# A change to a kernel

A Trainium2 kernel in raw Bass. Each change is traced through the code before it is run; then its result is given, and at the end why.

## The inputs

From the reference program:

~~~python
D_MODEL = 1024
BATCH = 1
SEQ = 256
DEPTH = 2
N_MIXERS = 2
N_HEADS = 16
HEAD_DIM = D_MODEL // N_HEADS
Q_BLOCK = 128
CONV_WIDTH = 3
D_FF = 4 * D_MODEL
PLE_DIM = 256
N_ATTN = (DEPTH + 1) // 2
N_CONV = DEPTH // 2
RMS_EPS = 1e-6
NEG_INF = -1e30
CHUNK = 64
N_A_LAYERS = DEPTH // 2
N_B_LAYERS = DEPTH - N_A_LAYERS
RWKV_HEAD = 64
RWKV_HEADS = D_MODEL // RWKV_HEAD
DECAY_LORA = 64
A_LORA = 64
GATE_LORA = 160
LNX_EPS = 64e-5
DA_HEAD_DIM = 64
DA_HEADS = D_MODEL // (2 * DA_HEAD_DIM)
DA_V_DIM = 2 * DA_HEAD_DIM
ROPE_DIM = DA_HEAD_DIM // 4
ROPE_THETA = 500000.0
SUBLN_EPS = 1e-5
D_FF_2 = ((8 * D_MODEL + 3 * 256 - 1) // (3 * 256)) * 256
NORM_EPS = 1e-6
_drawn_inputs = setup_inputs
def setup_inputs(seed=0):
    out = dict(first_inputs(seed))
    for name, value in second_inputs(seed + 1).items():
        if name != "x":
            out[name + "_2"] = value
    return out
def setup_inputs(seed=0):
    import zlib
    import numpy as np
    out = dict(_drawn_inputs(seed))
    spreads = {}
    factors = {'g_mix_2': 6.025,
     'g_ffn_2': 40.462,
     'rw_w1_2': 24.266,
     'rw_w2_2': 23.449,
     'rw_a0_2': 6.699,
     'rw_k_k_2': 123.078,
     'rw_k_a_2': 4.032,
     'rw_lnx_w_2': 200.0,
     'rw_lnx_b_2': 200.0,
     'kv_g_2': 200.0,
     'k_norm_g_2': 200.0,
     'da_q_norm_g_2': 200.0,
     'da_lam_q1_2': 4.24,
     'da_lam_k1_2': 3.249,
     'da_lam_q2_2': 46.01,
     'da_lam_k2_2': 8.0,
     'da_subln_g_2': 200.0,
     'rw_w0_2': 3.651}
    for name, (base, spread) in spreads.items():
        noise = np.random.default_rng([zlib.crc32(name.encode()), seed]).standard_normal(out[name].shape)
        drawn = base * np.exp(spread * noise) if base else spread * noise
        out[name] = __import__('jax').numpy.asarray(drawn.astype(out[name].dtype))
    for name, factor in factors.items():
        out[name] = (out[name] * factor).astype(out[name].dtype)
    return out
~~~

## The kernel

This version passes the check below. Parts that the changes do not touch are left out, as marked.

~~~python
import concourse.bass as bass
from concourse import mybir
import math
import numpy as np
F32 = mybir.dt.float32
F32R = mybir.dt.float32r
ALU = mybir.AluOpType
ACT = mybir.ActivationFunctionType
AX = mybir.AxisListType
D = 1024
S = 256
NH = 16
# ... lines 13 to 17 left out
C_I64 = 192
# ... lines 19 to 21 left out
C_BD = 1152
# ... lines 23 to 29 left out
def constant_array():
    c = np.zeros((128, C_N), np.float32)
# ... lines 32 to 37 left out
    c[:, C_I64:C_I64 + 64] = r6 == q6
# ... lines 39 to 45 left out
    c[:, C_BD:C_BD + 128] = same
    c[:, C_CM:C_CM + 128] = np.where(q > r, np.float32(NEG), 0)
    c[:, C_DM:C_DM + 128] = np.where((q // 64) > (r // 64), np.float32(NEG), 0)
    c[:, C_TRI:C_TRI + 128] = r <= q
    c[:, C_ONE:C_ONE + 128] = 1.0
    inv = np.power(np.float32(500000.0), -np.arange(0, 16, 2, dtype=np.float32) / np.float32(16))
    ang = np.arange(256, dtype=np.float32)[:, None] * inv[None, :].astype(np.float32)
    c[:, C_COS:C_COS + 16] = np.cos(ang).reshape(2, 128, 8).transpose(1, 0, 2).reshape(128, 16)
    c[:, C_SIN:C_SIN + 16] = np.sin(ang).reshape(2, 128, 8).transpose(1, 0, 2).reshape(128, 16)
# ... lines 55 to 65 stand in the diff
    "weights_pool": "wa0 first mc md rg",
    "conv_act": "cn cg zc zh",
    "conv_dve": "zp c3 zb cl",
    "inputs_act": "kn ts lf sig pp rn gf gg vna mh ht shsq",
    "inputs_dve": "bo ka kk0 mix mixd mixl mixw mk nat ns one rkm tk vnd xg",
}
SHARED = {name: group for group, names in GROUPS.items() for name in names.split()}
class Signals:
# ... lines 74 to 77 left out
        if self.nc is not None and name not in self.sems:
            self.sems[name] = self.nc.alloc_semaphore("s_" + name)
        return self.sems.get(name)
    def step(self, name, key, by):
# ... lines 82 to 85 left out
    def inc(self, name, *key):
        return self.step(name, key, 1)
    def dma(self, name, *key):
        return self.step(name, key, 16)
    def at(self, name, *key):
        return self.sem(name), self.table[(name,) + key] if self.nc is not None else 1
# ... lines 92 to 94 left out
    def wait_ge(self, sem, value):
        if sem is not None and self.past.get(sem.name, 0) < value:
            self.past[sem.name] = value
            self.e.wait_ge(sem, value)
# ... lines 99 to 225 left out
    def add(self, src, cols=D, gain=None, whole=False):
# ... lines 227 to 239 left out
class Memory:
    def __init__(self, nc):
# ... lines 242 to 245 left out
        self.PS = nc.alloc_psum_tensor("PS", [128, 4096], F32)
# ... lines 247 to 252 left out
        self.CC = self.sb("CC", [128, C_N])
# ... lines 254 to 295 left out
        self.RN, self.KK, self.KN = ar("RN", 5, [128, 2, D]), ar("KK", 6, [128, 2, D]), ar("KN", 12, [128, 2, D])
        self.TS, self.SG, self.AG = ar("TS", 7, [128, 2, D]), ar("SGR", 7, [128, 2, D]), ar("AGR", 8, [128, 2, D])
        self.PI, self.PP, self.PX = ar("PI", 11, [128, 2, D]), ar("PP", 13, [128, 2, D]), ar("PX", 0, [128, 2, D])
        self.TT, self.VN, self.GG = ar("TT", 7, [128, 2, D]), ar("VN", 2, [128, 2, D]), ar("GGR", 3, [128, 2, D])
        self.NS, self.BO, self.PE = sm(320, 32), sm(352, 32), sm(384, 32)
        self.lanes = [self.lane(s) for s in range(4)]
# ... lines 302 to 311 left out
    def at(self, name, where, shape, dt=F32):
        return self.nc.alloc_sbuf_tensor_at(name, shape, dt, offset=where)
# ... lines 314 to 322 left out
    def small(self, lo, n=1):
        return self.SM[:, lo:lo + n]
    def bank(self, b, lo=0, hi=512, p0=0, p1=128):
        return self.PS[p0:p1, b * 512 + lo:b * 512 + hi]
# ... lines 327 to 330 left out
    def lane(self, s):
        z = Lane()
        sl = [(0, 1), (11, 13), (4, 7), (9, 10)][s]
        def cut(name, j, extra, shape):
            return self.ar(f"{name}_{s}", sl[j], shape, F32, extra)
        z.T4 = cut("T4", 0, 0, [128, 2, 4, 128])
        z.LG = cut("LG", 0, 4096, [128, 2, 2, 128])
        z.MG = cut("MG", 0, 6144, [128, 2, 2, 128])
        z.XX = cut("XX", 1, 0, [128, 2, 2, 64])
# ... lines 340 to 348 stand in the diff
        z.bk, z.s = (b0, b0 + 1), s
        z.two = self.pair(b0).rearrange("p (b x) -> p b x", b=2)
        return z
def half(x):
    return slice(64 * x, 64 * x + 64)
QUADS = [(m, c, h) for m in range(2) for c in range(2) for h in range(2)]
HALVES = (slice(0, 4), slice(4, 8))
ATTN_BLOCKS = ((0, 128), (128, 384))
def tokens(m):
    return slice(128 * m, 128 * m + 128)
def tensor_program(e, M, U, sg):
    inc, at = sg.inc, sg.at
    w = Waits(e)
    bank, CC, ID, ONES, SW = M.bank, M.CC, M.ID, M.ONES, M.SW
    XS0, XS1 = M.XS
    def mm(o, l, r, start, stop):
        return e.matmul(o, l, r, start=start, stop=stop, skip_group_check=True)
    def tr(o, x):
        return e.transpose(o, x, ID)
    def busy(n, b, c=C_LV, width=512):
        for _ in range(n):
            mm(bank(b, 0, width), ID, CC[:, c:c + width], True, True)
# ... lines 371 to 380 left out
    def across(i, xs, k, m, banks, start, stop):
        h, l = split(i)
        for n in range(2):
            c = slice(n * 512, n * 512 + 512)
# ... lines 385 to 416 left out
    def enter(s, u, tb, banks, own, between=None):
# ... lines 418 to 482 left out
    mm(bank(6, 128, 256, 0, 16), M.FL[:, 16:32], CC[:, C_TRI:C_TRI + 128], False, True).then_inc(*inc("gate", 1))
# ... lines 484 to 486 left out
    def attention(a, QT, KT, V, uv, uo):
# ... lines 488 to 509 left out
        for s in range(12):
# ... lines 511 to 520 left out
            if s < 8:
# ... lines 522 to 525 left out
                for qb, (c0, c1) in enumerate(ATTN_BLOCKS):
                    for hl in range(2):
                        t = mm(bank(hl, c0, c1), QT[half(hl), s, tokens(qb)], KT[half(hl), s, 0:c1 - c0], True, True)
                        if qb:
                            t.then_inc(*inc("scores", a, s, hl))
# ... lines 531 to 768 left out
    def ob(z, b, lo, n, h):
        return bank(z.bk[b], lo, lo + n, 64 * h, 64 * h + 64)
    NAT = (M.KK, M.RN, M.AG, M.KN)
    def natural(x, p, m, c, h):
        return x[half(c), m, p * 128 + 64 * h:p * 128 + 64 * h + 64]
    def lane_turn(p, z):
        for m in range(2):
            if p < 4:
                w.wait_ge(*(at("gg", 0), at("gg", 1), at("vna"), at("vnd"))[z.s])
            else:
                w.wait_ge(*at("yd" if m else "ya", p - 4))
            for x, src in enumerate(NAT):
                t = tr(bank(z.bk[m], x * 128, x * 128 + 128), src[:, m, p * 128:p * 128 + 128])
            t.then_inc(*inc("t4p", p, m))
    def lane_gram(p, z):
        T4 = z.T4
        for m in range(2):
            w.wait_ge(*at("t4", p, m))
# ... lines 787 to 791 left out
    def lane_gram2(p, z):
        T4 = z.T4
        w.wait_ge(*at("xm", p))
        for m, c, h in QUADS:
            t = mm(ob(z, h, m * 128, 128, c).rearrange("p (x t) -> p x t", x=2), T4[half(h), m, 3, half(c)], T4[half(h), m, 0:2, half(c)], True, True)
        t.then_inc(*inc("gram", p, 1))
    def lane_flip(p, z, n):
        if n == 0:
            w.wait_ge(*at("mg", p))
        w.wait_ge(*at("xx", p, n))
        for m in range(2):
            t = tr(bank(z.bk[0], m * 128, m * 128 + 128), z.XX[:, m, :, :].rearrange("p b j -> p (b j)"))
        t.then_inc(*inc("xflip", p, n))
    def lane_below(p, z, n):
        w.wait_ge(*at("xt", p, n))
        for m, c, h in QUADS:
            t = mm(ob(z, c, m * 64, 64, h), z.LG[half(c), h, m, 0:64], z.XX[half(c), m, h, :], True, True)
        t.then_inc(*inc("below", p, n))
    def lane_grow(p, z, n):
        w.wait_ge(*at("z", p, n))
        if n < 4:
            for m, c, h in QUADS:
                t = mm(ob(z, h, m * 64, 64, c), z.XT[half(h), m, c, :], z.Z[half(h), c, m, :], True, True)
        else:
            for m, c, h in QUADS:
                t = mm(ob(z, m, c * 32, 32, h), z.Z[half(h), c, m, :], z.XT[half(h), m, c, 32:64], True, True)
        t.then_inc(*inc("grown", p, n))
    def lane_input(p, z):
        w.wait_ge(*at("xt5", p, 1))
        w.wait_ge(*at("vna"))
        w.wait_ge(*at("vnd"))
        for m, c, h in QUADS:
            t = mm(ob(z, c, m * 64, 64, h), z.MG[half(c), h, m, 0:64], natural(M.VN, p, m, c, h), True, True)
        t.then_inc(*inc("input", p))
    def lane_solved(p, z):
        w.wait_ge(*at("am", p))
        w.wait_ge(*at(f"acols{z.s}", p))
        for m, c, h in QUADS:
            t = mm(ob(z, h, m * 128, 128, c), z.XT[half(h), m, c, :], z.AM[half(h), c, m, :], True, True)
        t.then_inc(*inc("solved", p))
    def lane_mix(p, z):
        w.wait_ge(*at("wz", p))
        w.wait_ge(*at("lb", p))
        for m, c, h in QUADS:
# ... lines 836 to 870 stand in the diff
            for p, z in lanes:
                lane_flip(p, z, n)
            for p, z in lanes:
# ... lines 874 to 889 stand in the diff
        w.wait_ge(*at("yd" if m else "ya", 6))
        for k in range(4):
            t = tr(bank(m, k * 128, k * 128 + 128), M.RN[:, m, tokens(k)])
        t.then_inc(*inc("yturned", m))
    def quarter(d):
        w.wait_ge(*at("yg", d))
        for m in range(2):
            for k in range(2):
                t = tr(bank(d, m * 256 + k * 128, m * 256 + k * 128 + 128), M.RN[:, m, d * 256 + k * 128:d * 256 + k * 128 + 128])
        t.then_inc(*inc("yturned", d))
    w.wait_ge(*at("ya", 5))
    w.wait_ge(*at("yd", 5))
# ... lines 902 to 904 left out
    w.wait_ge(*at("ya", 7))
# ... lines 906 to 919 left out
    def ffn(i, s):
# ... lines 921 to 931 left out
        for g in range(1, 6):
# ... lines 933 to 944 left out
            else:
                w.wait_ge(*at("hl", s, g - 1))
            columns(None, range(u, u + nd), M.HX[(g - 1) % 2], range(nd), (4, 5, 6, 7), g == 1, False)
        u = U[f"fd{i}5"]
        w.wait_ge(*at("hl", s, 5))
# ... lines 950 to 978 left out
def scalar_program(e, M, U, sg):
    inc, at = sg.inc, sg.at
    w = Waits(e)
    bank, pair, blocks4, small = M.bank, M.pair, M.blocks4, M.small
# ... lines 983 to 986 left out
    def copy(o, x, **kw):
        return e.activation(o, x, ACT.Copy, **kw)
# ... lines 989 to 992 left out
    def round_unit(i):
# ... lines 994 to 1001 left out
        if i in U.tails:
            o, x = M.SW[i % NSPLIT].rearrange("p (k n) -> p k n", k=4), t[:, 0:640].rearrange("p (k n) -> p k n", k=4)
            copy(o[:, :, 0:128], x[:, :, 0:128])
            copy(o[:, :, 128:256].rearrange("p k (r n) -> p k r n", r=4),
                 x[:, :, 128:160].unsqueeze(2).to_broadcast([128, 4, 4, 32])).then_inc(*inc("hi", i))
        elif i in U.whole:
            copy(M.SW[i % NSPLIT][:, 0:cols], t[:, 0:cols]).then_inc(*inc("hi", i))
        else:
            sc = M.GT[:, g:g + 1] if g is not None and g != "f" else 1.0
            copy(M.SH[i % NSPLIT][:, 0:cols], t[:, 0:cols], scale=sc).then_inc(*inc("hi", i))
# ... lines 1012 to 1014 left out
    def split_x(s, m, banks, o=XH0):
        for n, b in enumerate(banks):
            w.wait_ge(*at("turned", s, m, n))
            copy(o[:, HALVES[n], tokens(m)], bank(b).rearrange("p (b t) -> p b t", b=4)).then_inc(*inc("xh", s, m, n))
# ... lines 1019 to 1035 left out
    copy(M.FT[:, :], bank(4, 0, 256, 0, 16)).then_inc(*inc("ft"))
# ... lines 1037 to 1040 left out
    act(M.FE, M.FE, ACT.Ln, bias=1.0).then_inc(*inc("lnf"))
# ... lines 1042 to 1045 left out
    def exps(a, j):
        for hl in range(2):
            h = 2 * j + hl
            w.wait_ge(*at("top", a, j, hl))
# ... lines 1050 to 1054 left out
    def flip(a, x):
        w.wait_ge(*at("flipped", a, x))
        copy(M.AB[a == "da"][6 + x % 4][:, :], bank(2, 0, 384)).then_inc(*inc("pta", a, x))
    def values(a, V):
        for m in range(2):
            w.wait_ge(*U.result(at, a + "v", m))
            copy(V[:, m, 0:512], bank(4 + 2 * m), scale=small(500 + m)).then_inc(*inc("va", a, m))
    for s, n in enumerate((28, 29, 30, 30, 31, 32, 33, 34, 34, 35, 35)):
        if s >= 3:
            w.wait_ge(*at("pv", "a0", s - 3))
            copy(XH0[:, s - 3, :], bank(3, 0, 256)).then_inc(*inc("oh", "a0", s - 3))
# ... lines 1066 to 1080 left out
    def mlp(i, s, before, banks, P, u):
# ... lines 1082 to 1090 left out
        for g, n in ((1, 19), (2, 35), (3, 51)):
            rounded(u + n)
            for z in range(2):
# ... lines 1094 to 1096 left out
                copy(M.HX[g % 2][0][:, HALVES[z], :], M.HU[:, HALVES[z], :]).then_inc(*inc("hh", s, g, z))
# ... lines 1098 to 1109 left out
    def gate(i, s, P, m):
        w.wait_ge(*U.result(at, s, m))
        w.wait_ge(*at("rt", s))
        for n in range(2):
            act(M.SG_[i][:, m, n * 512:n * 512 + 512], bank(P + 2 * m + n), ACT.Sigmoid, scale=small(500 + m)).then_inc(*inc("sg", s, m, n))
# ... lines 1115 to 1133 left out
    for m in range(2):
        w.wait_ge(*U.result(at, "cv", m))
        w.wait_ge(*at("pw", "cv", 0))
        copy(M.CN[:, m, :], pair(4 + 2 * m), scale=M.S2[:, m:m + 1]).then_inc(*inc("cn", m))
    for m in range(2):
        rounded(122 + m)
        w.wait_ge(*at("cturned", m))
        copy(M.CG[:, :, tokens(m)], pair(4 + 2 * m).rearrange("p (b t) -> p b t", b=8)).then_inc(*inc("cg", m))
    for j in range(8):
# ... lines 1143 to 1145 left out
        copy(M.ZC[:, j, :], M.ZP[:, j, :], scale=small(224 + j)).then_inc(*inc("zc", j))
    for y in range(4):
        bs = slice(2 * y, 2 * y + 2)
        w.wait_ge(*at("zb", y))
        copy(XH1[:, bs, :], M.ZB[:, bs, :]).then_inc(*inc("zh", y))
# ... lines 1151 to 1157 left out
    def shifted(m):
        for n in range(2):
            w.wait_ge(*at("shifted", m, n))
            copy(M.HT[:, HALVES[n], 1 + 128 * m:129 + 128 * m], bank(4 + 2 * m + n).rearrange("p (b t) -> p b t", b=4)).then_inc(*inc("ht", m, n))
# ... lines 1162 to 1171 left out
    def mixed(i, xh):
        for g in range(2):
            w.wait_ge(*at("mix", i, g))
            copy(xh[:, HALVES[g], :], M.XI[:, HALVES[g], :]).then_inc(*inc("mh", i, g))
# ... lines 1176 to 1178 left out
    for m in range(2):
        w.wait_ge(*U.result(at, "rk", m))
        copy(M.KN[:, m, :], pair(2 * m)).then_inc(*inc("kn", m))
    for m in range(2):
        w.wait_ge(*at("kk0", m))
        act(M.TS[:, m, :], M.KK[:, m, :], ACT.Square).then_inc(*inc("ts", m))
# ... lines 1185 to 1187 left out
    copy(M.LFA[64:128, :], bank(5, 0, 256, 64, 128)).then_inc(*inc("lf", 1))
# ... lines 1189 to 1201 left out
    act(M.PI[:, :, :], ps2, ACT.Exp, scale=EM05)
    act(M.PP[:, :, :], ps2, ACT.Exp, scale=-EM05).then_inc(*inc("pp"))
    rounded(237)
    w.wait_ge(*at("tk"))
    for m in range(2):
        w.wait_ge(*U.result(at, "rr", m))
        copy(M.RN[:, m, :], pair(2 * m)).then_inc(*inc("rn", m))
# ... lines 1209 to 1213 left out
    for m in range(2):
        w.wait_ge(*U.result(at, "g2", m))
        copy(M.GG[:, m, :], pair(4 + 2 * m)).then_inc(*inc("gg", m))
    rounded(249)
    w.wait_ge(*U.result(at, "rv", 0))
    copy(M.VN[:, 0, :], pair(0)).then_inc(*inc("vna"))
    def lane_turned(p, z):
        for m in range(2):
            w.wait_ge(*at("t4p", p, m))
            copy(z.T4[:, m, :, :].rearrange("p x t -> p (x t)"), bank(z.bk[m])).then_inc(*inc("t4", p, m))
    def lane_flip(p, z, n):
        w.wait_ge(*at("xflip", p, n))
        copy(z.XT[:, :, :, :].rearrange("p m c i -> p (m c i)"), bank(z.bk[0], 0, 256)).then_inc(*inc("xt", p, n))
    def lane_grown(p, z):
        w.wait_ge(*at("grown", p, 4))
        for hl in range(2):
            r = slice(64 * hl, 64 * hl + 32)
            copy(z.XT[r, :, :, 32:64], z.two[:, :, 0:64][r].rearrange("p m (c i) -> p m c i", c=2)).then_inc(*inc("xt5", p, hl))
    def lane_input(p, z):
        w.wait_ge(*at("input", p))
        copy(z.AM[:, :, :, 64:128], z.two[:, :, 0:128].rearrange("p c (m x) -> p c m x", m=2)).then_inc(*inc("am", p))
# ... lines 1235 to 1270 stand in the diff
    finish(2)
    finish(3)
    for d in (2, 3):
        rounded(248 + 2 * d)
        w.wait_ge(*at("yturned", d))
        copy(XH0[:, 2 * d:2 * d + 2, :].rearrange("p b (m t) -> p b m t", m=2), bank(d).rearrange("p (m b t) -> p b m t", m=2, b=2)).then_inc(*inc("yh", d))
    def ffn(i, s, u):
        for m in range(2):
# ... lines 1279 to 1284 left out
        for m in range(2):
            w.wait_ge(*U.result(at, s, m))
            act(M.RF[i][:, m, :], bank(2 + 2 * m), ACT.Silu, scale=small(500 + m)).then_inc(*inc("rf", s, m))
# ... lines 1288 to 1290 left out
        for g in range(1, 6):
# ... lines 1292 to 1296 left out
            copy(M.HX[g % 2][0][:, 0:nb, :], M.HU[:, 0:nb, :]).then_inc(*inc("hh", s, g))
# ... lines 1298 to 1306 left out
    for g, s, qk, b0, n in ((0, "da", M.QK, 4, 336), (1, "dq", M.QK2, 0, 344)):
        rounded(n)
        for m in range(2):
# ... lines 1310 to 1312 left out
            act(M.QS[:, m, :], pair(b0 + 2 * m), ACT.Square, scale=small(500 + m)).then_inc(*inc("qs", g, m))
            copy(qk[:, m, :], pair(b0 + 2 * m), scale=small(500 + m)).then_inc(*inc("qk", g, m))
    w.wait_ge(*at("gain2"))
    for g, dt, n in ((0, M.KT2, (344, 345)), (1, M.QT2, (348, 348))):
        for m in range(2):
            rounded(n[m])
            w.wait_ge(*at("qturned", g, m))
            copy(dt[:, :, tokens(m)], pair(2 * m).rearrange("p (b t) -> p b t", b=8), scale=M.GT[:, 81 + g:82 + g]).then_inc(*inc("dt", g, m))
    preload(ACT.Exp)
    for s, n in enumerate((349, 350, 351, 351, 352, 353, 354, 355, 355, 356, 356, 356)):
        if s >= 4:
            w.wait_ge(*at("on", s - 4))
            copy(XH0[:, s - 4, :], M.ON[:, :]).then_inc(*inc("oh", "da", s - 4))
# ... lines 1326 to 1340 left out
def vector_program(e, M, U, sg):
    inc, at = sg.inc, sg.at
    w = Waits(e)
    bank, pair, blocks4, small, CC = M.bank, M.pair, M.blocks4, M.small, M.CC
    XH0, XL0 = M.XS[0]
    done = [0]
    def tt(o, x, y, op):
        return e.tensor_tensor(o, x, y, op)
    def ts(o, x, a, op, b=None, op2=None):
        return e.tensor_scalar(o, x, a, b, op) if op2 is None else e.tensor_scalar(o, x, a, b, op, op2)
    def stt(o, x, a, y, op, op2):
        return e.scalar_tensor_tensor(o, x, a, y, op, op2)
# ... lines 1353 to 1359 left out
    def low(i):
# ... lines 1361 to 1365 left out
        else:
            stt(l[:, c], t[:, c], M.GT[:, g:g + 1], h[:, c].bitcast(F32), ALU.mult, ALU.subtract).then_inc(*inc("lo", i))
# ... lines 1368 to 1371 left out
    def mean_square(s):
        w.wait_ge(*at("sq", s))
        ts(M.RT, M.RT, 1.0 / D, ALU.mult, 1e-6, ALU.add).then_inc(*inc("rs", s))
    def spread_scale(s, b):
        w.wait_ge(*at("rt", s))
        for m in range(2):
            ts(M.DG[:, m, :], M.ID, small(500 + m), ALU.mult).then_inc(*inc("dg", s, m))
# ... lines 1379 to 1382 left out
    ts(M.GT[:, 82:83], M.GT[:, 82:83], 0.125, ALU.mult).then_inc(*inc("gain2"))
# ... lines 1384 to 1392 left out
    tt(wf, wf, M.GT[:, 0:8].unsqueeze(2).to_broadcast([128, 8, 16]), ALU.mult).then_inc(*inc("ff"))
# ... lines 1394 to 1397 left out
    def scaled_by_rows(name, o, b0, last, scale):
        w.wait_ge(*at("sbt", "a0"))
        for z in range(2):
            w.wait_ge(*at("used", last))
            stt(o[:, HALVES[z], :], blocks4(b0 + 2 * z), scale, M.SBT[:, :].unsqueeze(1).to_broadcast([128, 4, S]), ALU.mult, ALU.mult).then_inc(*inc(name, z))
# ... lines 1403 to 1407 left out
    for m in range(2):
        stt(FL[:, m * 16:m * 16 + 16], bank(5, m * 16, m * 16 + 16), small(500 + m), M.BFO, ALU.mult, ALU.add).then_inc(*inc("gates", m))
    w.wait_ge(*at("gates", 1))
    ts(FE, FL, -1.0, ALU.mult).then_inc(*inc("gates", 2))
    w.wait_ge(*at("gates", 2))
    tt(FE, FE, FL, ALU.min).then_inc(*inc("gates", 3))
    ts(FN, FL, 0.0, ALU.min).then_inc(*inc("gates", 4))
# ... lines 1415 to 1419 left out
    ts(M.CF[:, :], bank(6, 0, 256, 0, 16), -1.0, ALU.mult).then_inc(*inc("gates", 6))
# ... lines 1421 to 1431 left out
    ts(M.NLAM, LM[:, 5:6], LAM_INIT, ALU.subtract).then_inc(*inc("lam", 5))
    lows(27)
    def top(a, j):
        diff = a == "da"
        w.wait_ge(*(at("md") if diff else at("mc", 0 if j < 2 else 1)))
        for hl in range(2):
# ... lines 1438 to 1442 left out
            w.wait_ge(*at("scores", a, j, hl))
            for qb, (c0, c1) in enumerate(ATTN_BLOCKS):
                t = e.tensor_tensor_reduce(E[:, c0:c1], bank(hl, c0, c1), mask[:, c0:c1], -1.0, 3.0e38, ALU.add, ALU.min, small(2 * h + qb))
            t.then_inc(*inc("top", a, j, hl))
    def weights(a, j):
# ... lines 1448 to 1452 left out
        ts(small(96 + 2 * j, 2), small(66 + 4 * j, 2), M.NLAM, ALU.mult).then_inc(*inc("nl", j))
# ... lines 1454 to 1459 left out
    def values(a, V):
        for m in range(2):
            w.wait_ge(*U.result(at, a + "v", m))
            ts(V[:, m, 512:1024], bank(5 + 2 * m), small(500 + m), ALU.mult).then_inc(*inc("vd", a, m))
# ... lines 1464 to 1478 left out
    def root(s, m, by=None):
        q = M.RQ[:, m:m + 1]
        c0, c1 = M.SQ[:, 2 * m:2 * m + 1], M.SQ[:, 2 * m + 1:2 * m + 2]
        if by is None:
            stt(q, c0, D * 1e-6, c1, ALU.add, ALU.add).then_inc(*inc("nq", s, m))
            w.wait_ge(*at("np", s, m))
            ts(q, q, math.sqrt(D), ALU.mult).then_inc(*inc("q", s, m))
        else:
            stt(q, c0, c1, by[1][:, m:m + 1], ALU.add, ALU.mult).then_inc(*inc("q4", s, m))
            w.wait_ge(*at("q4", s, m))
            ts(q, q, D * 1e-6, ALU.add).then_inc(*inc("nq", s, m))
            w.wait_ge(*at("np", s, m))
            ts(q, q, math.sqrt(D), ALU.mult, by[0][:, m:m + 1], ALU.mult).then_inc(*inc("q", s, m))
    def add_normed(s, m):
        w.wait_ge(*at("q", s, m))
        for n in range(2):
            c = slice(n * 512, n * 512 + 512)
            stt(M.X[:, m, c], M.XN[:, m, c], M.RQ[:, m:m + 1], M.X[:, m, c], ALU.mult, ALU.add).then_inc(*inc("x", s, m, n))
# ... lines 1497 to 1499 left out
    def chain(s, before, banks, m, r, by=None):
# ... lines 1501 to 1513 left out
    def mlp(i, s, before, banks, P, u, r, by):
# ... lines 1515 to 1525 left out
        for m in range(2):
            w.wait_ge(*at("relu", s, m))
            stt(M.HN[i][:, m, :], pair(P if m else Q + 2), 0.0, M.RN_[i][:, m, :], ALU.max, ALU.mult).then_inc(*inc("hn", s, m))
# ... lines 1529 to 1535 left out
        for g in (1, 2, 3):
            lows(u + 3 + 16 * g)
            for z in range(2):
# ... lines 1539 to 1541 left out
                stt(M.HU[:, HALVES[z], :], blocks4(Q + 2 * z), 0.0, M.HR[:, HALVES[z], :], ALU.max, ALU.mult).then_inc(*inc("hu", s, g, z))
# ... lines 1543 to 1590 left out
    for j in range(8):
        lows(129 + min(j, 5))
        w.wait_ge(*at("zc", j))
        stt(M.ZC[:, j, 1:S], M.ZP[:, j, 0:S - 1], small(216 + j), M.ZC[:, j, 1:S], ALU.mult, ALU.add).then_inc(*inc("c2", j))
        w.wait_ge(*at("c2", j))
        stt(M.ZC[:, j, 2:S], M.ZP[:, j, 0:S - 2], small(208 + j), M.ZC[:, j, 2:S], ALU.mult, ALU.add).then_inc(*inc("c3", j))
# ... lines 1597 to 1610 left out
    def shift_scale(m):
# ... lines 1612 to 1614 left out
        ts(small(500 + m), small(500 + m), 1.0 / D, ALU.mult, 1e-6, ALU.add).then_inc(*inc("rs", "sh", m))
        w.wait_ge(*at("rt", "sh", m))
        ts(M.DG[:, m, :], M.ID, small(500 + m), ALU.mult).then_inc(*inc("mixd", m))
# ... lines 1618 to 1654 left out
    KN, KK, RN, AG, TT = M.KN, M.KK, M.RN, M.AG, M.TT
# ... lines 1656 to 1665 left out
    for m in range(2):
        w.wait_ge(*at("kn", m))
        tt(KK[:, m, :], KN[:, m, :], row(R_KK)[:, :], ALU.mult).then_inc(*inc("kk0", m))
    for m in range(2):
        ns = M.NS[:, 16 * m:16 * m + 16]
        w.wait_ge(*at("ts", m))
        e.tensor_reduce(ns, heads(M.TS, m), AX.X, ALU.add).then_inc(*inc("ns0", m))
        w.wait_ge(*at("ns0", m))
        ts(ns, ns, 1e-24, ALU.max).then_inc(*inc("ns", m))
# ... lines 1675 to 1678 left out
    for m in range(2):
        w.wait_ge(*at("nsp", m))
        tt(heads(KK, m), heads(KK, m), M.NS[:, 16 * m:16 * m + 16].unsqueeze(2).to_broadcast([128, 16, 64]), ALU.mult).then_inc(*inc("kk", m))
    lows(232)
    mix(3, M.XV)
    for m in range(2):
        w.wait_ge(*at("sig", 1, 1))
        stt(RN[:, m, :], AG[:, m, :], 1.0, row(R_KA)[:, :], ALU.subtract, ALU.mult).then_inc(*inc("ka", m))
    lows(235)
    w.wait_ge(*at("ka", 1))
    stt(KN[:, :, :], RN[:, :, :], 1.0, KN[:, :, :], ALU.add, ALU.mult).then_inc(*inc("tk"))
# ... lines 1690 to 1694 left out
    tt(TT[:, :, :], RN[:, :, :], KN[:, :, :], ALU.mult).then_inc(*inc("rkk"))
    w.wait_ge(*at("pp"))
    tt(KN[:, :, :], KN[:, :, :], M.PI[:, :, :], ALU.mult).then_inc(*inc("nat", 0))
    tt(RN[:, :, :], RN[:, :, :], M.PP[:, :, :], ALU.mult).then_inc(*inc("nat", 1))
# ... lines 1699 to 1703 left out
    stt(KK[:, :, :], KK[:, :, :], -1.0, M.PX[:, :, :], ALU.mult, ALU.mult).then_inc(*inc("nat", 2))
# ... lines 1705 to 1713 left out
    e.tensor_copy(M.VN[:, 1, :], pair(2)).then_inc(*inc("vnd"))
    def m4(c, n):
        return CC[:, c:c + n].unsqueeze(1).unsqueeze(1).to_broadcast([128, 2, 2, n])
    def lane_gram(p, z):
        w.wait_ge(*at("gram", p, 0))
        tt(z.LG[:, :, :, :], z.two[:, :, 0:256].rearrange("p b (m t) -> p b m t", m=2), m4(C_SUC, 128), ALU.mult).then_inc(*inc("lg", p))
        w.wait_ge(*at("scr2"))
        tt(z.XX[:, :, :, :].rearrange("p m b j -> p b m j"), z.two[:, :, 256:384].rearrange("p b (m j) -> p b m j", m=2), m4(C_M1, 64), ALU.mult).then_inc(*inc("xm", p))
        w.wait_ge(*at("xm", p))
        tt(z.XX[:, :, :, :], z.XX[:, :, :, :], m4(C_I64, 64), ALU.add).then_inc(*inc("xx", p, 0))
    def lane_gram2(p, z):
        w.wait_ge(*at("gram", p, 1))
        tt(z.MG[:, :, :, :], z.two[:, :, 0:256].rearrange("p b (m t) -> p b m t", m=2), m4(C_SUC, 128), ALU.mult).then_inc(*inc("mg", p))
    def lane_below(p, z, n):
        w.wait_ge(*at("below", p, n))
        tt(z.Z[:, :, :, :], z.two[:, :, 0:128].rearrange("p c (m j) -> p c m j", m=2), m4(C_LV + 64 * n, 64), ALU.mult).then_inc(*inc("z", p, n))
    def lane_grow(p, z, n):
        xp = z.XX[:, :, :, :].rearrange("p m b j -> p b m j")
        w.wait_ge(*at("grown", p, n))
        tt(xp, xp, z.two[:, :, 0:128].rearrange("p b (m j) -> p b m j", m=2), ALU.add).then_inc(*inc("xx", p, n + 1))
    def lane_input(p, z):
        e.tensor_copy(z.LG[:, :, :, 0:64], AG[:, :, p * 128:p * 128 + 128].rearrange("p m (h x) -> p h m x", h=2)).then_inc(*inc("lb", p))
# ... lines 1736 to 1760 stand in the diff
        def stat(base):
            return small(base, 32).rearrange("p (m h) -> p m h", m=2)[:, :, 4 * d:4 * d + 4]
        def each(x):
            return x.unsqueeze(3).to_broadcast([128, 2, 4, 64])
        mean, var = stat(416), stat(448)
        if step == 0:
            w.wait_ge(*at("ya", 2 * d + 1))
            w.wait_ge(*at("yd", 2 * d + 1))
            e.tensor_reduce(mean, y, AX.X, ALU.add).then_inc(*inc("ysum", d))
        elif step == 1:
            w.wait_ge(*at("ysum", d))
            ts(mean, mean, 1.0 / 64, ALU.mult).then_inc(*inc("ymean", d))
        elif step == 2:
            w.wait_ge(*at("ymean", d))
            tt(y, y, each(mean), ALU.subtract).then_inc(*inc("yc", d))
        elif step == 3:
            w.wait_ge(*at("yq", d))
            e.tensor_reduce(var, KK[:, :, c].rearrange("p m (h v) -> p m h v", v=64), AX.X, ALU.add).then_inc(*inc("yvar", d))
        elif step == 4:
            w.wait_ge(*at("yvar", d))
            ts(var, var, 1.0 / 64, ALU.mult, 64e-5, ALU.add).then_inc(*inc("yv", d))
        elif step == 5:
            w.wait_ge(*at("yp", d))
            tt(y, y, each(var), ALU.mult).then_inc(*inc("yn", d))
        elif step == 6:
            w.wait_ge(*at("yn", d))
            tt(y2, y2, row(R_LW)[:, c].unsqueeze(1).to_broadcast([128, 2, 256]), ALU.mult).then_inc(*inc("yw", d))
        elif step == 7:
            w.wait_ge(*at("bv", d))
            w.wait_ge(*at("yw", d))
            tt(y2, y2, M.VN[:, :, c], ALU.add).then_inc(*inc("yb", d))
# ... lines 1792 to 1795 left out
    for p0 in (0, 4):
        lanes = [(p0 + z.s, z) for z in M.lanes]
        def finish_first(step):
            if p0:
                for d in range(2):
                    finish(d, step)
        finish_first(0)
        for p, z in lanes:
            lane_gram(p, z)
        finish_first(1)
        for p, z in lanes:
            lane_gram2(p, z)
        finish_first(2)
        finish_first(3)
        for n in range(5):
            for p, z in lanes:
# ... lines 1812 to 1816 left out
            if n < 4:
                for p, z in lanes:
                    lane_grow(p, z, n)
            if n == 0:
                finish_first(5)
                finish_first(6)
            elif n == 1:
                finish_first(8)
        for p, z in lanes:
# ... lines 1826 to 1836 stand in the diff
    for step in range(5):
        for d in (2, 3):
            finish(d, step)
    for d in (2, 3):
        lows(246 + 2 * d)
        for step in range(5, 9):
            finish(d, step)
# ... lines 1844 to 1847 left out
    def add(s, before, m, scaled=False):
        w.wait_ge(*U.result(at, before, m))
        for n in range(2):
            x, o = M.X[:, m, n * 512:n * 512 + 512], bank(4 + 2 * m + n)
            if scaled:
                stt(x, o, small(500 + m), x, ALU.mult, ALU.add).then_inc(*inc("x", s, m, n))
            else:
                tt(x, x, o, ALU.add).then_inc(*inc("x", s, m, n))
    def ffn(i, s, before, u):
# ... lines 1857 to 1873 left out
        for g in range(1, 6):
# ... lines 1875 to 1877 left out
            tt(M.HR[:, 0:nb, :], M.PS[:, 0:nb * 256].rearrange("p (b t) -> p b t", b=nb), M.SBT[:, :].unsqueeze(1).to_broadcast([128, nb, S]), ALU.mult).then_inc(*inc("gs", s, g))
# ... lines 1879 to 1881 left out
            rest(M.HX[g % 2][1][:, 0:nb, :], M.HU[:, 0:nb, :], M.HX[g % 2][0][:, 0:nb, :]).then_inc(*inc("hl", s, g))
# ... lines 1883 to 1890 left out
    def norms(g, m):
# ... lines 1892 to 1895 left out
        ts(nq, nq, 1.0 / 64, ALU.mult, 1e-6, ALU.add).then_inc(*inc("nqs", g, m))
# ... lines 1897 to 1909 left out
    def normed(g, qk, m):
# ... lines 1911 to 1913 left out
        tt(hm, hm, small(256 + 16 * m, 16).unsqueeze(2).to_broadcast([128, 16, 64]), ALU.mult).then_inc(*inc("qn", g, m))
# ... lines 1915 to 1937 left out
    for s, n in enumerate((349, 350, 351, 351, 352, 353, 354, 355, 355, 356, 356, 356)):
# ... lines 1939 to 1948 left out
        if 3 <= s < 11:
            j = s - 3
            w.wait_ge(*at("sumsq", j))
            ts(RR, bank(3, 256, 258), 1.0 / 128, ALU.mult, 1e-5, ALU.add).then_inc(*inc("rsum", j))
            w.wait_ge(*at("rp", j))
            tt(M.RD[:, :, :], M.ID.unsqueeze(1).to_broadcast([128, 2, 128]), RR.unsqueeze(2).to_broadcast([128, 2, 128]), ALU.mult).then_inc(*inc("rd", j))
# ... lines 1955 to 1961 left out
def gpsimd_program(e, M, U, sg):
    inc, at = sg.inc, sg.at
    w = Waits(e)
    small, CC = M.small, M.CC
    def tt(o, x, y, op):
        return e.tensor_tensor(o, x, y, op)
# ... lines 1968 to 1985 left out
    for g in range(2):
        for x, (g0, c0) in enumerate(((0, C_COS), (8, C_SIN), (8, C_COS), (0, C_SIN))):
            t = tt(M.RG[:, g, x, :].rearrange("p (m j) -> p m j", m=2), CC[:, c0:c0 + 16].rearrange("p (m j) -> p m j", m=2),
                   M.QG[:, g, g0:g0 + 8].unsqueeze(1).to_broadcast([128, 2, 8]), ALU.mult)
# ... lines 1990 to 1994 left out
    cm = CC[:, C_CM:C_CM + 128].unsqueeze(1).to_broadcast([128, NH, 128])
# ... lines 1996 to 1999 left out
    for j in range(8):
        w.wait_ge(*at("ri", "a0", j))
        for hl in range(2):
            h = 2 * j + hl
# ... lines 2004 to 2016 left out
    for s in ("p0", "cv"):
# ... lines 2018 to 2024 left out
    for m in range(2):
        root("rw", m)
        w.wait_ge(*at("rs", "sh", m))
        power(small(500 + m), M.MHW[:, 0:1]).then_inc(*inc("rt", "sh", m))
    for m in range(2):
        w.wait_ge(*at("ns", m))
        power(M.NS[:, 16 * m:16 * m + 16], M.MHW[:, 0:16]).then_inc(*inc("nsp", m))
# ... lines 2032 to 2040 stand in the diff
        bo = M.BO.rearrange("p (m h) -> p m h", m=2)[:, :, 4 * d:4 * d + 4]
        w.wait_ge(*at("outs", 2 * d + 1))
        w.wait_ge(*at("bo"))
        tt(v, v, bo.unsqueeze(3).to_broadcast([128, 2, 4, 64]), ALU.mult).then_inc(*inc("bv0", d))
        w.wait_ge(*at(f"row{R_LB % NPAR}", R_LB))
        w.wait_ge(*at("bv0", d))
        tt(M.VN[:, :, c], M.VN[:, :, c], M.PR[R_LB % NPAR][:, c].unsqueeze(1).to_broadcast([128, 2, 256]), ALU.add).then_inc(*inc("bv", d))
    def spread(d):
        v = small(448, 32).rearrange("p (m h) -> p m h", m=2)[:, :, 4 * d:4 * d + 4]
# ... lines 2050 to 2057 stand in the diff
            spread(d)
    root_mean("f0")
    root_mean("da")
    for g in range(2):
        for m in range(2):
            w.wait_ge(*at("nqs", g, m))
            power(small(256 + 16 * m, 16), M.MHW[:, 0:16]).then_inc(*inc("nqp", g, m))
    for j in range(11):
# ... lines 2066 to 2077 left out
def sync_program(e, M, U, sg, A, out):
    inc, at, dma = sg.inc, sg.at, sg.dma
    w = Waits(e)
    small = M.small
# ... lines 2082 to 2089 left out
    def load_unit(i):
# ... lines 2091 to 2093 left out
        for p0, p1, c0, c1, src in x if isinstance(x, list) else [(0, 128, 0, U.cols[i], x)]:
            o = t[p0:p1, c0:c1]
# ... lines 2096 to 2123 left out
    w.wait_ge(*at("sc0", "p0", 1))
# ... lines 2125 to 2128 left out
    w.wait_ge(*at("eg", "p0", 1, 1))
# ... lines 2130 to 2187 left out
    M = Memory(nc)
# ... lines 2189 to 2236 left out
~~~

## The check

Each version is built for the chip and then run in the instruction-level simulator with its race detector on. The run must end, and the outputs must be finite and agree with the reference within bounds. A version can fail by a data race, a semaphore race, a deadlock, NaN or inf, wrong values, a read of memory that it has not written, or a refusal by the build. The simulator fills memory that was never written with NaN and refuses most reads of bytes that still belong to an earlier tile.

## Change 1, to the kernel above

~~~diff
--- before.py
+++ after.py
@@ -55,11 +55,11 @@
     return c
 GROUPS = {
     "scan_pe": "t4p gram xflip below grown input solved mixed outs state ydone",
-    "scan_act": "t4 xt xt5 am wz tc ya",
-    "scan_dve": "lg xm xx mg z lb et tb yd",
+    "scan_act": "t4 xt xt5 am wz ee ya",
+    "scan_dve": "lg xm xx mg z lb qtl tc yd",
     "output_act": "yq yh",
     "output_dve": "yc yv yg yl",
-    "output_pool": "bv0 bv yp zeros",
+    "output_pool": "bv0 bv yp",
     "own_dve": "none q4 q c2 ns0 hhd kk tb0 ysum ymean yvar yn yw yb nq0 rope nl pth z0 rkk",
     "gates_act": "expf lnf explam ft",
     "gates_dve": "gates lam ff gain2",
@@ -340,9 +340,8 @@
         z.XT = cut("XT", 1, 1024, [128, 2, 2, 64])
         z.Z = cut("Z", 1, 2048, [128, 2, 2, 64])
         z.TC = cut("TC", 1, 0, [128, 3, 64])
-        z.TB = cut("TB", 1, 1024, [128, 3, 128])
         z.AM = cut("AM", 1, 3072, [128, 2, 2, 128])
-        z.ET = cut("ET", 1, 3072, [128, 2, 2, 128])
+        z.ET = cut("ET", 1, 3072, [128, 2, 2, 64])
         z.WZ = cut("WZ", 1, 5120, [128, 2, 2, 128])
         z.QT = cut("QT", 1, 7168, [128, 2, 2, 64])
         b0 = (4, 6, 0, 2)[s]
@@ -836,35 +835,35 @@
             t = mm(ob(z, c, m * 128, 128, h), z.WZ[half(c), h, m, 0:64], z.LG[half(c), h, m, :], True, True)
         t.then_inc(*inc("mixed", p))
     def lane_outputs(p, z):
-        w.wait_ge(*at("et", p, 1))
+        w.wait_ge(*at("ee", p))
         for m, c, h in QUADS:
             mm(ob(z, c, 256 + m * 64, 64, h), natural(M.AG, p, m, c, h), z.WZ[half(c), h, m, 64:128], m == 0, False)
         for m, c, h in QUADS:
-            t = mm(ob(z, c, 256 + m * 64, 64, h), natural(M.KN, p, m, c, h), natural(M.VN, p, m, c, h), False, m == 0)
-        for m in range(2):
-            for h in range(2):
-                for c in range(2):
-                    mm(ob(z, c, m * 128 + h * 64, 64, c), z.LG[half(c), h, m, 64:128], z.WZ[half(c), h, m, 64:128], False, False)
-        for m in range(2):
-            for h in range(2):
-                for c in range(2):
-                    t = mm(ob(z, c, m * 128 + h * 64, 64, c), z.MG[half(c), h, m, 64:128], natural(M.VN, p, m, c, h), False, False)
+            mm(ob(z, c, 256 + m * 64, 64, h), natural(M.KN, p, m, c, h), natural(M.VN, p, m, c, h), False, m == 0)
+        for m, c, h in QUADS:
+            mm(ob(z, c, m * 64, 64, h), z.LG[half(c), h, m, 64:128], z.WZ[half(c), h, m, 64:128], False, False)
+        for m, c, h in QUADS:
+            t = mm(ob(z, c, m * 64, 64, h), z.MG[half(c), h, m, 64:128], natural(M.VN, p, m, c, h), False, False)
         t.then_inc(*inc("outs", p))
     def lane_state(p, z, g):
         m, c = g // 2, g % 2
-        if g:
-            w.wait_ge(*at("tc", p, g - 1))
-            mm(bank(z.bk[c], 256 + m * 64, 320 + m * 64), z.ET[:, m, c, :], z.TC[:, g - 1, :], False, True).then_inc(*inc("state", p, g))
+        w.wait_ge(*at("tc", p, g - 1))
+        for h in range(2):
+            mm(ob(z, c, 256 + m * 64, 64, h), z.ET[half(h), m, c, :], z.TC[half(h), g - 1, :], False, False)
+        for h in range(2):
+            t = mm(ob(z, c, 256 + m * 64, 64, h), CC[half(h), C_I64:C_I64 + 64], z.TC[half(h), g - 1, :], False, True)
+        t.then_inc(*inc("state", p, g))
     def lane_carry(p, z, g):
         m, c = (g + 1) // 2, (g + 1) % 2
-        w.wait_ge(*at("tb", p, g))
-        t = mm(bank(z.bk[c], m * 128, m * 128 + 128, 64 * c, 64 * c + 64), z.QT[:, c, m, :], z.TB[:, g, :], False, True)
+        w.wait_ge(*at("tc", p, g))
+        for h in range(2):
+            t = mm(ob(z, c, m * 64, 64, h), z.QT[half(h), c, m, :], z.TC[half(h), g, :], False, True)
         if g == 2:
             t.then_inc(*inc("ydone", p))
     for p0 in (0, 4):
         lanes = [(p0 + z.s, z) for z in M.lanes]
         w.wait_ge(*at("nat", 3))
-        for step in (lane_turn, lane_gram, lane_gram2):
+        for step in (lane_gram, lane_gram2) if p0 else (lane_turn, lane_gram, lane_gram2):
             for p, z in lanes:
                 step(p, z)
         for n in range(5):
@@ -874,16 +873,22 @@
                 lane_below(p, z, n)
             for p, z in lanes:
                 lane_grow(p, z, n)
-        for step in (lane_input, lane_solved, lane_mix, lane_outputs):
+        for step in (lane_input, lane_solved, lane_mix):
             for p, z in lanes:
                 step(p, z)
-        for g in range(3):
-            for p, z in lanes:
-                if g:
-                    lane_carry(p, z, g - 1)
-                lane_state(p, z, g)
-        for p, z in lanes:
-            lane_carry(p, z, 2)
+        for t in range(7):
+            if t < 4:
+                lane_outputs(*lanes[t])
+            for g in range(3):
+                if 0 <= t - 1 - g < 4:
+                    p, z = lanes[t - 1 - g]
+                    lane_carry(p, z, g)
+                    if g < 2:
+                        lane_state(p, z, g + 1)
+            if t > 3 and not p0:
+                lane_turn(t, M.lanes[t - 4])
+        if not p0:
+            lane_turn(7, M.lanes[3])
     uo = U["ro"]
     w.wait_ge(*at("yg", 1))
     for m in range(2):
@@ -1235,36 +1240,38 @@
     def lane_solved(p, z):
         w.wait_ge(*at("solved", p))
         copy(z.WZ[:, :, :, :].rearrange("p b m x -> p b (m x)"), z.two[:, :, 0:256]).then_inc(*inc("wz", p))
-    def lane_state(p, z, g):
-        w.wait_ge(*(at("state", p, 1) if g else at("outs", p)))
-        w.wait_ge(*at("decay"))
-        copy(z.TC[:, g, :], bank(z.bk[g], 256, 320), scale=small(384 + 8 * g + p)).then_inc(*inc("tc", p, g))
+    def lane_mix(p, z):
+        w.wait_ge(*at("qtl", p))
+        copy(z.ET[:, :, :, :].rearrange("p m c k -> p c m k"), z.two[:, :, 0:256].rearrange("p c (m x) -> p c m x", m=2)[:, :, :, 0:64]).then_inc(*inc("ee", p))
     def lane_y(p, z):
         w.wait_ge(*at("ydone", p))
-        pc = slice(p * 128, p * 128 + 128)
-        copy(M.RN[0:64, :, pc], bank(z.bk[0], 0, 256, 0, 64).rearrange("p (m t) -> p m t", m=2)).then_inc(*inc("ya", p))
+        for h in range(2):
+            t = copy(M.RN[0:64, :, p * 128 + 64 * h:p * 128 + 64 * h + 64], bank(z.bk[0], 0, 128, 64 * h, 64 * h + 64).rearrange("p (m v) -> p m v", m=2))
+        t.then_inc(*inc("ya", p))
     def finish(d):
         w.wait_ge(*at("yc", d))
         c = slice(256 * d, 256 * d + 256)
         act(M.KK[:, :, c], M.RN[:, :, c], ACT.Square).then_inc(*inc("yq", d))
     for p0 in (0, 4):
         lanes = [(p0 + z.s, z) for z in M.lanes]
-        for p, z in lanes:
-            lane_turned(p, z)
+        if not p0:
+            for p, z in lanes:
+                lane_turned(p, z)
         for n in range(5):
             for p, z in lanes:
                 lane_flip(p, z, n)
             if p0 and not n:
                 finish(0)
                 finish(1)
-        for step in (lane_grown, lane_input, lane_solved):
+        for step in (lane_grown, lane_input, lane_solved, lane_mix):
             for p, z in lanes:
                 step(p, z)
-        for g in range(2):
-            for p, z in lanes:
-                lane_state(p, z, g)
-        for p, z in lanes:
-            lane_y(p, z)
+        for t in range(4):
+            lane_y(*lanes[t])
+            if t and not p0:
+                lane_turned(3 + t, M.lanes[t - 1])
+        if not p0:
+            lane_turned(7, M.lanes[3])
     for m in range(2):
         w.wait_ge(*at("yturned", m))
         copy(XH0[:, 0:4, tokens(m)], bank(m).rearrange("p (b t) -> p b t", b=4)).then_inc(*inc("yh", m))
@@ -1736,25 +1743,16 @@
     def lane_mix(p, z):
         w.wait_ge(*at("mixed", p))
         tt(z.QT[:, :, :, :], z.two[:, :, 0:256].rearrange("p c (m x) -> p c m x", m=2)[:, :, :, 64:128],
-           z.T4[:, :, 1, :].rearrange("p m (c i) -> p c m i", c=2), ALU.add)
-        w.wait_ge(*at("zeros", p))
-        for hl in range(2):
-            r = half(hl)
-            tt(z.ET[r, :, :, r].rearrange("p m c k -> p c m k"), z.two[r, :, 0:256].rearrange("p c (m x) -> p c m x", m=2)[:, :, :, 0:64],
-               CC[r, C_I64:C_I64 + 64].unsqueeze(1).unsqueeze(1).to_broadcast([64, 2, 2, 64]), ALU.add).then_inc(*inc("et", p, hl))
+           z.T4[:, :, 1, :].rearrange("p m (c i) -> p c m i", c=2), ALU.add).then_inc(*inc("qtl", p))
     def lane_state(p, z, g):
-        bd = CC[:, C_BD:C_BD + 128].rearrange("p (h v) -> p h v", h=2)
-        o = z.TB[:, g, :].rearrange("p (h v) -> p h v", h=2)
-        if g < 2:
-            w.wait_ge(*at("tc", p, g))
-            tt(o, z.TC[:, g, :].unsqueeze(1).to_broadcast([128, 2, 64]), bd, ALU.mult).then_inc(*inc("tb", p, g))
-        else:
-            w.wait_ge(*at("state", p, 2))
-            w.wait_ge(*at("decay"))
-            stt(o, bank(z.bk[0], 320, 384).unsqueeze(1).to_broadcast([128, 2, 64]), small(400 + p), bd, ALU.mult, ALU.mult).then_inc(*inc("tb", p, g))
+        w.wait_ge(*(at("state", p, g) if g else at("outs", p)))
+        w.wait_ge(*at("decay"))
+        ts(z.TC[:, g, :], bank(z.bk[g % 2], 256 + 64 * (g // 2), 320 + 64 * (g // 2)), small(384 + 8 * g + p), ALU.mult).then_inc(*inc("tc", p, g))
     def lane_y(p, z):
         w.wait_ge(*at("ydone", p))
-        e.tensor_copy(RN[64:128, :, p * 128:p * 128 + 128], bank(z.bk[1], 0, 256, 64, 128).rearrange("p (m t) -> p m t", m=2)).then_inc(*inc("yd", p))
+        for h in range(2):
+            t = e.tensor_copy(RN[64:128, :, p * 128 + 64 * h:p * 128 + 64 * h + 64], bank(z.bk[1], 0, 128, 64 * h, 64 * h + 64).rearrange("p (m v) -> p m v", m=2))
+        t.then_inc(*inc("yd", p))
     def finish(d, step):
         c = slice(256 * d, 256 * d + 256)
         y, y2 = RN[:, :, c].rearrange("p m (h v) -> p m h v", v=64), RN[:, :, c]
@@ -1826,11 +1824,12 @@
             lane_input(p, z)
         for p, z in lanes:
             lane_mix(p, z)
-        for g in range(3):
-            for p, z in lanes:
-                lane_state(p, z, g)
-        for p, z in lanes:
-            lane_y(p, z)
+        for t in range(7):
+            for g in range(3):
+                if 0 <= t - g < 4:
+                    lane_state(*lanes[t - g], g)
+            if t > 2:
+                lane_y(*lanes[t - 3])
     for m in range(2):
         w.wait_ge(*at("yh", m))
         rest(XL0[:, 0:4, tokens(m)], bank(m).rearrange("p (b t) -> p b t", b=4), XH0[:, 0:4, tokens(m)]).then_inc(*inc("yl", m))
@@ -2032,9 +2031,6 @@
     for c in range(2):
         w.wait_ge(*U.result(at, "rr", 1))
         e.memset(M.PX[64 * c:64 * c + 1, :, :], 1.0).then_inc(*inc("px1", c))
-    def clear(p, z):
-        w.wait_ge(*at("solved", p))
-        e.memset(z.ET[:, :, :, :], 0.0).then_inc(*inc("zeros", p))
     def bonus(d):
         c = slice(256 * d, 256 * d + 256)
         v = M.VN[:, :, c].rearrange("p m (h v) -> p m h v", v=64)
@@ -2050,8 +2046,6 @@
         w.wait_ge(*at("yv", d))
         power(v, M.MHW[:, 0:8].rearrange("p (m h) -> p m h", m=2)).then_inc(*inc("yp", d))
     for d0 in (0, 2):
-        for z in M.lanes:
-            clear(2 * d0 + z.s, z)
         for d in (d0, d0 + 1):
             bonus(d)
         for d in (d0, d0 + 1):
~~~

### Trace

1. The hunks, in order.
 - GROUPS: `et`, `tb` and `zeros` go, `tc` moves from scan_act to scan_dve, and `ee` (ACT) and `qtl` (DVE) are new.
 - Lane memory: TB is removed, and ET shrinks to [128,2,2,64].
 - Tensor: outputs, state and carry work per head. The tail loop is skewed, and `lane_turn` for p=4..7 moves into the first group's tail.
 - Scalar: `lane_mix` copies ET, `lane_state` is gone, `lane_y` makes two copies, and `lane_turned` for 4..7 moves earlier.
 - Vector: QT now signals `qtl`, TC is written here, `lane_y` is split, and the tail is skewed.
 - GpSimd: the `clear` memset is gone.

2. Lane bytes in slot 1. XX is 0..1024, TC 0..768, XT 1024..2048, Z 2048..3072, AM 3072..5120, ET now 3072..4096, WZ 5120..7168 and QT 7168..8192. Nothing grows. Does ET overwrite a live AM? AM is read by `lane_solved`. The path to the ET write is solved, `wz`, mixed, `qtl`, then the ACT copy. That chain orders it.

3. Is all of ET written, with no memset left? `copy(z.ET[...].rearrange("p m c k -> p c m k"), ...[:, :, :, 0:64])` covers 128 partitions × 2 × 2 × 64, the whole tile. Its source is `mixed`, written at `ob(z, c, m*128, 128, h)` for both c, m and h, so both banks' columns 0..255 are fully written.

4. Is the state algebra the same? The old ET was block diagonal over heads with I64 added, multiplied by TC. The new form is ET[half(h)]ᵀ·TC[half(h)] plus I·TC[half(h)]. `c[:, C_I64:C_I64+64] = r6 == q6` is an identity in each 64-row half, judging by the name r6 and its old use on both halves. The sum is equal, now formed in PSUM. Operand partitions agree: half(h) on both sides, output half(h).

5. Accumulation bits. For m=0 the AG·WZ matmuls carry start=True at (c,h). On trn2 that clears the 2 KiB bank on the two quadrants of half h. All four (c,h) pairs clear before any m=1 write. Columns 320..383 and the y columns 0..127 then find clear bits, so m=1 AG·WZ and LG·WZ overwrite while KN·VN and MG·VN add. No later start lands in that bank before `lane_turn`. The Trainium skill's PSUM page states this overwrite-on-clear rule. The old mixed data in columns 0..127 is therefore replaced.

6. Are those mixed columns still being read then? `lane_outputs` waits `ee(p)`, and ACT waited `qtl(p)` before its copy, so both readers are finished. ACT and DVE do not read the banks together either, since ACT waits for the DVE read to complete.

7. Row tiles in one bank. `lane_outputs` uses row tile c into bank c only. `lane_state` and `lane_carry` use row tile h into bank c at output half h, so tiles (0,0) and (64,64) may be in flight in one bank. The skill's measured collision is row tiles sharing a bank × quadrant; here the quadrants differ. It also quotes a vendor sentence that forbids different row tiles in one bank at once, so a doubt remains on silicon. The untouched `lane_grow` at n=4 issues `ob(z, m, c*32, 32, h)` from `Z[half(h)]`, the identical geometry, and that version passes this check. Between outputs and state the row tile for a quadrant changes, but state waits `tc`, which waits `outs`.

8. TC values. g=0 reads bk[0] 256..319 with scalar 384+p. g=1 reads bk[1] 256..319 with 392+p. g=2 reads bk[0] 320..383 with 400+p, the old stt's scalar. `decay` is still awaited. A PSUM source with one [128,1] scalar into SBUF is legal on Vector.

9. Bank overlap in the skew, lane 0. DVE reads bk[0] for tc0. PE's next accesses to this lane, carry 0 and state 1 in bk[1], wait for tc0. `state(0,1)` is raised after both, so DVE's bk[1] read meets no write. Carry 1 and state 2 wait tc1, and carry 2 waits tc2. After `ydone`, ACT reads only bk[0] and DVE only bk[1].

10. Deadlock?
 - PE t=0: outs0. t=1: outs1, then carry/state of lane 0, needing tc(0,0) from DVE t=0. t=3: outs3, lanes 2, 1, 0 at g=0, 1, 2, all needing tc from DVE t=2.
 - DVE t=3: state 0 of lane 3 (outs3), g=1 of lane 2, g=2 of lane 1, then y0 (ydone0 from PE t=3). All are available.
 - PE t=4: lanes 3, 2, 1, then turn 4 waits ya0 and yd0. DVE t=3 gives yd0, and ACT gives ya0 as its first tail step.
 - PE t=6: carry(lane 3, g=2) needs tc(3,2) from DVE t=5, which needs state(3,2) from PE t=5. Turn 6 waits y2, and turn 7 waits y3, which DVE t=6 supplies.
 - ACT: y0, y1, turned 4, y2, turned 5, y3, turned 6, turned 7. y1 needs ydone1, issued before turn 4. y2 needs ydone2 at PE t=5, after turn 4, which needs only y0. No cycle.
 - Second group: no turns, and the grams wait for t4 already produced.

11. Early turns: are sources or T4 disturbed? Turns 4..7 read columns 512 and up of KK, RN, AG and KN. The y copies of p=0..3 write RN columns below 512, and finishes 0 and 1 touch columns 0..511. T4's last reader is the DVE QT add, which ACT observed through `qtl`. PE's gram reads lie before `ydone`. Banks: m=0 waits `ya`, bk[0]'s last reader, and m=1 waits `yd`, bk[1]'s. DVE's tc2 read of bk[0] precedes ydone.

12. y layout. The output holds time in rows 64h.., values in columns m*64, bank c. `RN[0:64, :, p*128+64h...]` receives bk[0] and `RN[64:128]` receives bk[1], matching the former rows c and columns (h v). For h≠c the copy shifts partitions by 64; input and output carry separate start quadrants in the skill's Vector model, so that is expressible. Carry uses QT[half(h), c, m] with TC[half(h), g], at m,c = (0,1), (1,0), (1,1), the old order.

13. TC over XX. DVE writes TC after `outs`, beyond the last xflip and below reads. Second-group `xm` writes follow `gram(p,0)` and DVE's own `ydone` wait, so PE's carry reads are over.

14. Waits lost with `clear`: `solved` on GpSimd and `zeros` on Vector. `bonus` still waits `outs(2d+1)` and `bo`, so VN is not changed before its readers. Nothing printed still waits on `zeros`, `et` or `tb`. Each regrouped name has one engine incrementing it.

15. The writer of AM columns 0..63 behind `acols` is left out. For p≥4 its reuse wait cannot be read. ET now ends inside the old range, and its last read, state(p,2), still precedes ydone, ya and yd.

16. After the loop, banks 4..7 wait ya5/yd5, banks 0 and 1 wait ya6/yd6, and `ya` 7 is awaited. These match each bank's new reader.

17. Weighing: no fault followed from the printed lines. The riskiest new access is the early transpose into bk[m], closed by `w.wait_ge(*at("yd" if m else "ya", p - 4))`. The per-head row tiles in one bank and the unseen `acols` wait are the remaining doubts. The forecast is that the version passes.

Verdict before the run: it passes the check (chance of passing: 84 in 100).

### Result

The version passed the check. It also gave the right result on a Trainium2 chip.

## Why change 1 passed

A near version failed with a data race:

~~~text
PsumBankConflict: PSUM bank conflict (core 0): DVE READ(PS) and the earlier PE WRITE(PS) both use PSUM bank 5, partitions 0-31, and nothing orders them: the earlier instruction is PE instruction #4752 and engine DVE is only synchronized with PE instructions through #4751.
Prior Instruction I-10937 :  PE Matmult out=[dt.float32@PS_set+2560:[[4096, 64], [1, 64]]] in=[dt.float32@TC_0_179_set:[[192, 64], [1, 64]], dt.float32@QT_0_183_set+128:[[256, 64], [1, 64]]] start_tensor_calc=False stop_tensor_calc=True tile_size=(64, 64) tile_position=(0, 0) 
[cut]
~~~

From that version to this one:

~~~diff
--- before.py
+++ after.py
@@ -883,7 +883,7 @@
                 if 0 <= t - 1 - g < 4:
                     p, z = lanes[t - 1 - g]
+                    lane_carry(p, z, g)
                     if g < 2:
                         lane_state(p, z, g + 1)
-                    lane_carry(p, z, g)
             if t > 3 and not p0:
                 lane_turn(t, M.lanes[t - 4])
~~~

The easiest thing to break is the order of the two PSUM writers in the skewed tail. For one `g`, `lane_carry(p, z, g)` and `lane_state(p, z, g + 1)` use the same bank, `z.bk[(g + 1) % 2]`. Vector's `lane_state(p, z, g + 1)` waits for these matmuls only through `at("state", p, g + 1)`, then reads that bank. This version issues `lane_carry(p, z, g)` first, so the increment on the last state matmul comes after the carry. The Trainium skill states that matmuls complete in program order, so the wait covers both writers.

The near version issued the carry after the increment. Its message shows this: the output at +2560 is bank 5, column 0; the inputs are `TC_0` at offset 0 and `QT_0` at +128, which is carry `g = 0` of lane 0 (`c = 1`, `m = 0`). PE #4752 is that carry, and DVE was synchronized only through #4751, likely the last state matmul. The DVE read is likely the `z.TC[:, 1, :]` scaling from bank 5, columns 256 to 319. The columns differ, but the deciding rule, in the message and the skill's PSUM page alike, goes by bank and partitions. The kernel before the change also called `lane_carry(p, z, g - 1)` before `lane_state(p, z, g)`. The near version on a chip: not run.

The trace in hindsight. The forecast was right. Step 9 decided it: "`state(0,1)` is raised after both, so DVE's bk[1] read meets no write" is exactly the order that the near version broke. It did not quote the completion rule behind it. The last step ranked the early transpose as the riskiest access, while the near failure lay in the carry and state pair. Step 4 took the identity rows from the name `r6`, and step 15 left the `acols` writer open. The pass settles the `acols` reuse and the row-tile doubt of step 7 for the check; the separate chip run gave the right result with that geometry.

To carry over. When a tail loop is reordered, check for each semaphore that every matmul writing the bank its waiter reads is either issued no later than the incrementing matmul or itself waits for that read, even where the columns differ.
